# A change to a kernel

A Trainium2 kernel in raw Bass. Each change is traced through the code before it is run; then its result is given, and at the end why.

## The inputs

From the reference program:

~~~python
D_MODEL = 1024
BATCH = 1
SEQ = 512
DEPTH = 2
CHUNK = 64
Q_BLOCK = 128
PLE_DIM = 256
EPS = 1e-6
NEG_INF = -1e30
SGU_WIDTH = 512
SGU_GROUPS = 4
SGU_GROUP_DIM = SGU_WIDTH // SGU_GROUPS
SGU_BLOCK = 128
POOL_WINDOWS = (2, 4, 8, 16)
POOL_WIDTH = 512
POOL_GROUPS = len(POOL_WINDOWS)
POOL_GROUP_DIM = POOL_WIDTH // POOL_GROUPS
MLA_HEADS = 4
MLA_NOPE = 128
MLA_ROPE = 64
MLA_QK = MLA_NOPE + MLA_ROPE
MLA_V = 128
MLA_WIDTH = MLA_HEADS * MLA_V
MLA_Q_RANK = 256
MLA_KV_RANK = 128
ROPE_THETA = 10000.0
SB_HEADS = 4
SB_HEAD_DIM = 128
SB_WIDTH = SB_HEADS * SB_HEAD_DIM
N_BRANCH = 4
IN_SIZES = (SGU_WIDTH, SGU_WIDTH, SGU_WIDTH,
            POOL_WIDTH, POOL_WIDTH,
            MLA_Q_RANK, MLA_KV_RANK, MLA_ROPE, MLA_WIDTH,
            SB_WIDTH, SB_WIDTH, SB_WIDTH, SB_WIDTH,
            N_BRANCH * D_MODEL)
N_IN = sum(IN_SIZES)
kernel_name = 'hybrid_gated_parallel_streaming_block'
~~~

The reference program's inputs, by name, type and shape:

~~~text
x: float32 [1, 512, 1024]
p: float32 [2, 1, 512, 256]
positions: int32 [1, 512]
norm_g: float32 [2, 1024]
w_in: float32 [2, 1024, 9664]
ln_v_g: float32 [2, 512]
ln_v_b: float32 [2, 512]
sgu_w: float32 [2, 4, 128, 128]
sgu_b: float32 [2, 4, 128]
w_a_out: float32 [2, 512, 1024]
pool_w: float32 [2, 4, 128, 128]
pool_scale: float32 [2, 512]
w_b_out: float32 [2, 512, 1024]
cq_norm_g: float32 [2, 256]
w_uq: float32 [2, 256, 768]
ckv_norm_g: float32 [2, 128]
w_ukv: float32 [2, 128, 1024]
q_norm_g: float32 [2, 192]
k_norm_g: float32 [2, 192]
w_c_out: float32 [2, 512, 1024]
w_d_out: float32 [2, 512, 1024]
w_o: float32 [2, 1024, 1024]
w_ple: float32 [2, 256, 1024]
ple_norm_g: float32 [2, 1024]
w_ple_gate: float32 [2, 1024, 1024]
~~~

## The kernel

This version passes the check below. Parts that the changes do not touch are left out, as marked.

~~~python
from contextlib import ExitStack
import numpy as np
import concourse.bass as bass
from concourse import mybir
F32 = mybir.dt.float32
F32R = mybir.dt.float32r
BF16 = mybir.dt.bfloat16
I32 = mybir.dt.int32
ALU = mybir.AluOpType
ACT = mybir.ActivationFunctionType
AXIS_X = mybir.AxisListType.X
P = 128
D_MODEL, SEQ, DEPTH = 1024, 512, 2
KD = D_MODEL // P
TB = SEQ // P
G = 4
# ... lines 17 to 24 left out
PAD = 16
WIN = PAD + SEQ
# ... lines 27 to 34 left out
RING = 4
def chunk_order():
    names = [f"lat{i}" for i in range(4)] + [f"av{i}" for i in range(4)] + [f"bx{i}" for i in (3, 2, 1, 0)]
# ... lines 38 to 65 left out
CC, CONSTS = columns(("ident", P), ("ones", P), ("negtri", P), ("neg_i", P), ("mask_c", P), ("mask_d", P),
                     ("keep", 1), ("inv_edge", G * PAD), ("inv_win", G), ("freq", 1))
# ... lines 68 to 81 left out
def after(n):
    assert n >= 0
    return n + 1
# ... lines 85 to 90 left out
def build(nc, x_in, p_in, pos_in, w_in, par_in, rows_in, const_in, out):
    ctx = ExitStack()
    with ctx:
# ... lines 94 to 100 left out
        h_hi = sb("h_hi", [P, KD * SEQ], F32R)
        h_lo = sb("h_lo", [P, KD * SEQ], F32R)
        act_at = (nc.sbuf_base + 31) // 32 * 32
        sb("act", [P, 4 * WIDE])
        w_hi_t = [sb(f"w_hi{s}", [P, 8, P], F32R) for s in range(RING)]
# ... lines 106 to 110 left out
        edge = sb("edge", [P, G * PAD])
        cs_tok = sb("cs_tok", [P, TB, 2, HALF])
        gain_row = sb("gain_row", [P, 2, 2, HALF])
        q_cos = sb("q_cos", [P, TB, 2, HALF])
        q_sin = sb("q_sin", [P, TB, 2, HALF])
        par = sb("par", [P, DEPTH * PARAMS])
        small = sb("small", [P, SMALL])
        eps = sb("eps", [P, 1])
        gain_d = sb("gain_d", [P, 2 * ROPE])
        ring_at = (nc.sbuf_base - P + 255) // 256 * 256 + P
        sb("arena", [P, (RING * CH + ARENA + 256) // 4])
        arena_at = ring_at + RING * CH
        def at(name, offset, shape, dt=F32, base=arena_at):
            return nc.alloc_sbuf_tensor_at(name, shape, dt, offset=base + offset)
        w_raw_t = [at(f"w_raw{s}", s * CH, [P, 8, P], F32, ring_at) for s in range(RING)]
        w_lo_t = [at(f"w_lo{s}", s * CH, [P, 8, P], F32R, ring_at) for s in range(RING)]
        def plan(start, stop, *items):
            made, o = [], start * K
            for name, shape, dt in items:
                made.append(at(name, o, [P, *shape], dt))
                o += -(-int(np.prod(shape)) * 4 // 32) * 32
            assert o <= stop * K <= ARENA, (items, o)
            return made
        act_hi = at("act_hi", 0, [P, 2 * WIDE], F32R, act_at)
        act_lo = at("act_lo", 2 * WIDE * 4, [P, 2 * WIDE], F32R, act_at)
        pooled_t = at("pooled_t", 0, [P, WIDE], F32, act_at)
        sz_b = at("sz_b", 2 * WIDE * 4, [P, WIDE], F32, act_at)
        xb, trail_a, trail_b = plan(0, 13, ("xb", [G, WIN], F32), ("trail_a", [WIN], F32), ("trail_b", [WIN], F32))
        n_sq, n_acc, n_r = plan(24, 32, ("n_sq", [2, SEQ], F32), ("n_acc", [SEQ], F32), ("n_r", [SEQ], F32))
        n_hi, n_lo = plan(24, 28, ("n_hi", [SEQ], F32R), ("n_lo", [SEQ], F32R))
        cqn_hi, cqn_lo, ckvn_hi, ckvn_lo = plan(
            24, 36, ("cqn_hi", [2, SEQ], F32R), ("cqn_lo", [2, SEQ], F32R), ("ckvn_hi", [SEQ], F32R),
            ("ckvn_lo", [SEQ], F32R))
        vn_hi, vn_lo, rows, mix_off, ln_t = plan(
            36, 58, ("vn_hi", [TB, SEQ], F32R), ("vn_lo", [TB, SEQ], F32R), ("rows", [SEQ], F32),
            ("mix_off", [G, P], F32), ("ln_t", [P], F32))
        lat_t, krs, r_b, n_t, xh = plan(
            58, 79, ("lat_t", [TB, 3 * P], F32), ("krs", [TB, 2, HALF], F32), ("r_b", [SEQ], F32),
            ("n_t", [2, SEQ], F32), ("xh", [TB, SEQ], F32))
        (lat_sq,) = plan(71, 77, ("lat_sq", [TB, 3 * P], F32))
        hi_3, lo_3, hi_2 = plan(65, 71, *[(n, [SEQ], F32R) for n in ("pool_hi3", "pool_lo3", "pool_hi2")])
        lo_2, hi_1 = plan(79, 83, *[(n, [SEQ], F32R) for n in ("pool_lo2", "pool_hi1")])
        lo_1, hi_0, lo_0 = plan(58, 64, *[(n, [SEQ], F32R) for n in ("pool_lo1", "pool_hi0", "pool_lo0")])
        pool_hi, pool_lo = (hi_0, hi_1, hi_2, hi_3), (lo_0, lo_1, lo_2, lo_3)
        (krr,) = plan(83, 84, ("krr", [TB, 2, HALF], F32))
        pos_i, ang, turns, freq = plan(0, 7, ("pos_i", [SEQ], I32), ("ang", [SEQ], F32), ("turns", [SEQ], F32),
                                       ("freq", [G + 1], F32))
        (c_st,) = plan(16, 20, ("c_st", [CONSTS], F32))
        (cs_t,) = plan(22, 24, ("cs_t", [SEQ], F32))
        (merged,) = plan(0, 16, ("merged", [KD, SEQ], F32))
        (mix_t,) = plan(16, 24, ("mix_t", [G, SEQ], F32))
        kn_hi, kn_lo, qn_hi, qn_lo, kr_hi, kr_lo, qr_hi, qr_lo = plan(
            36, 60, *[(n, [PAIR, SEQ], F32R) for n in ("kn_hi", "kn_lo", "qn_hi", "qn_lo")],
            *[(n, [SEQ], F32R) for n in ("kr_hi", "kr_lo", "qr_hi", "qr_lo")])
        k_sq, q_sq = plan(36, 46, ("k_sq", [TB, PAIR, P], F32), ("q_sq", [TB, PAIR, QK], F32))
        k_tok, q_tok, k_rot, q_rot = plan(
            60, 72, ("k_tok", [TB, PAIR, P], F32), ("q_tok", [TB, PAIR, P], F32),
            ("k_rot", [TB, PAIR, 2, HALF], F32), ("q_rot", [TB, PAIR, 2, HALF], F32))
        prob, pt_hi, pt_lo, sz_c, th_b, tmp = plan(
            60, 83, ("prob", [TRI], F32), ("pt_hi", [TRI], F32R), ("pt_lo", [TRI], F32R), ("sz_c", [SEQ], F32),
            ("th_b", [2, SEQ], F32), ("tmp", [SEQ], F32))
        (q_swap,) = plan(81, 83, ("q_swap", [TB, PAIR, 2, HALF], F32))
        (k_swap,) = plan(13, 14, ("k_swap", [TB, 2, HALF], F32))
        d_hi, d_lo = plan(24, 40, ("d_hi", [WIDE], F32R), ("d_lo", [WIDE], F32R))
        dq_hi, dq_lo, dk_hi, dk_lo, z_s, sp, s_hi, s_lo, sz_a, sz_d = plan(
            40, 72, *[(n, [SEQ], F32R) for n in ("dq_hi", "dq_lo", "dk_hi", "dk_lo")],
            ("z_s", [TRI], F32), ("sp", [TRI], F32), ("s_hi", [TRI], F32R), ("s_lo", [TRI], F32R),
            *[(n, [SEQ], F32) for n in ("sz_a", "sz_d")])
        (past,) = plan(72, 77, ("past", [TRI], F32))
        m_hi, m_lo = plan(40, 72, ("m_hi", [KD, SEQ], F32R), ("m_lo", [KD, SEQ], F32R))
        (m_part,) = plan(72, 76, ("m_part", [2, SEQ], F32))
        (th,) = plan(77, 85, ("th", [4, SEQ], F32))
        (e,) = plan(0, 16, ("e", [KD, SEQ], F32))
        p_raw, p_hi = plan(16, 24, ("p_raw", [2, SEQ], F32), ("p_hi", [2, SEQ], F32R))
        (p_lo,) = plan(32, 36, ("p_lo", [2, SEQ], F32R))
        o_acc, o_sq, o_r, o_t = plan(72, 84, ("o_acc", [SEQ], F32), ("o_sq", [2, SEQ], F32), ("o_r", [SEQ], F32),
                                     ("o_t", [2, SEQ], F32))
        o_hi, o_lo = plan(80, 84, ("o_hi", [SEQ], F32R), ("o_lo", [SEQ], F32R))
        ps = ctx.enter_context(nc.psum_tensor("ps", [P, 8 * 512], F32))
        def bank(b, n=512):
            return ps[:, b * 512:b * 512 + n]
        def banks(b, n, width):
            return ps[:, b * 512:(b + n) * 512].rearrange("p (b c) -> p b c", b=n)[:, :, 0:width]
        def sem(name):
            return ctx.enter_context(nc.semaphore(name))
        def sems(names):
            return [sem(n) for n in names.split()]
        x_loaded = [sem(f"x_loaded{d}") for d in range(KD)]
        pos_loaded, par_loaded, const_loaded, rows_loaded, p_loaded, out_stored = sems(
            "pos_loaded par_loaded const_loaded rows_loaded p_loaded out_stored")
        first_hi_made, first_lo_made, last_half = sems("first_hi_made first_lo_made last_half")
        raw_loaded = [sem(f"raw_loaded{s}") for s in range(RING)]
        slot_done = [sem(f"slot_done{s}") for s in range(RING)]
        w_hi_made, w_lo_made, mix_lo_made, mix_hi_kept = sems("w_hi_made w_lo_made mix_lo_made mix_hi_kept")
        dve_step, act_step = sems("dve_step act_step")
        ones_made, consts_made, rope_args, rope_sines, cs_ready, cs_taken = sems(
            "ones_made consts_made rope_args rope_sines cs_ready cs_taken")
        hx_hi_made, hx_made, n_squared, n_summed, n_total, n_var, n_root, n_diag, rb_ready, rb_made = sems(
            "hx_hi_made hx_made n_squared n_summed n_total n_var n_root n_diag rb_ready rb_made")
        gain_diag, gain_ready, gain_taken, h_scaled, h_hi_made, h_made = sems(
            "gain_diag gain_ready gain_taken h_scaled h_hi_made h_made")
        lat_squared, lat_var, lat_root, lat_scaled, lat_taken, lat_ready, lat_hi_made, lat_made = sems(
# ... lines 213 to 219 stand in the diff
        k_ready, k_squared, q_squared, q_taken, qk_var, qk_root, k_made, q_rotated = sems(
            "k_ready k_squared q_squared q_taken qk_var qk_root k_made q_rotated")
        t_ready, t_hi_made, t_made = sems("t_ready t_hi_made t_made")
        s_ready, s_max, exp_made, p_made, pt_ready, pt_hi_made, pt_made, oc_ready, oc_gated, oc_hi_made, act_c_made = sems(
            "s_ready s_max exp_made p_made pt_ready pt_hi_made pt_made oc_ready oc_gated oc_hi_made act_c_made")
        gb_tanh, yb_ready, yb_taken, cz_tanh, cz_taken = sems("gb_tanh yb_ready yb_taken cz_tanh cz_taken")
        dv_hi_made, dv_made, dq_made, dk_hi_made, dk_made = sems("dv_hi_made dv_made dq_made dk_hi_made dk_made")
        z_ready, z_masked, z_log, past_made, a_exp, at_ready, a_made, a_split, od_ready, od_gated, od_hi_made, act_d_made = sems(
            "z_ready z_masked z_log past_made a_exp at_ready a_made a_split od_ready od_gated od_hi_made act_d_made")
        az_tanh, az_taken, a_gated, a_hi_made, act_a_made, dz_tanh, dz_taken = sems(
            "az_tanh az_taken a_gated a_hi_made act_a_made dz_tanh dz_taken")
        g_tanh, y_ready, y_taken, m_done = sems("g_tanh y_ready y_taken m_done")
        x_moved, ple_hx_made, o_squared, o_summed, o_split, o_total, o_root, o_inv, p_split = sems(
            "x_moved ple_hx_made o_squared o_summed o_split o_total o_root o_inv p_split")
        e_ready, e_taken, gate_scaled, gate_tanh, x_made = sems("e_ready e_taken gate_scaled gate_tanh x_made")
        block = ctx.enter_context(nc.Block())
        def col(l, name, i=0):
            c = l * PARAMS + PC[name].start + i
            return par[:, c:c + 1]
        def sm(name, i=None, n=1):
            s = SM[name]
            return small[:, s] if i is None else small[:, s.start + i:s.start + i + n]
        def by_head(t, block):
            return t.rearrange("p (h t c) -> p h t c", h=G, t=TB)[:, :, block, :]
        def tile(t, i, n=SEQ):
            return t[:, i * n:(i + 1) * n]
        def number(l, name):
            return l * CHUNKS + AT[name]
        def end_of(l, name):
            c = number(l, name)
            return slot_done[c % RING], c // RING + 1
        def done(l, name):
            return slot_done[number(l, name) % RING]
        def low_made(c):
            if 0 < c < RING:
                return first_lo_made, after(c)
            return w_lo_made, after(c - (RING - 1) if c else 0)
        def gathered(l, name):
# ... lines 258 to 263 left out
            whole = {"bx": lambda: S_BX[i], "bz": lambda: S_BZ[i], "cz": lambda: S_CZ[i], "gb": lambda: S_M1 + 3 * i,
# ... lines 265 to 303 left out
        def _(sync):
# ... lines 305 to 327 left out
            for l in range(DEPTH):
                for name in ORDER:
                    if name == ROWS_BY:
                        if l:
                            sync.wait_ge(*end_of(l - 1, "wo7"))
# ... lines 333 to 379 left out
        def _(pe):
# ... lines 381 to 384 left out
            def mm3(o, a_hi, a_lo, b_hi, b_lo, first=True, last=True, skip=False):
                pe.matmul(o, a_hi, b_hi, start=first, stop=False, skip_group_check=skip)
                pe.matmul(o, a_hi, b_lo, start=False, stop=False, skip_group_check=skip)
                return pe.matmul(o, a_lo, b_hi, start=False, stop=last, skip_group_check=skip)
            def project(l, name, b):
                w_hi, w_lo = chunk(l, name)
                for k in range(KD):
                    last = mm3(bank(b), w_hi[:, k, :], w_lo[:, k, :], tile(h_hi, k), tile(h_lo, k), k == 0,
                               k == KD - 1)
                last.then_inc(done(l, name), 1)
            def project_rows(l, name, i, hi, lo, b, n=SEQ, between=None):
                if number(l, name):
                    w_hi, w_lo = chunk(l, name)
                else:
                    w_hi, w_lo = w_hi_t[0], w_lo_t[0]
                v_hi = w_hi[:].rearrange("p (k s) c -> p k (s c)", k=2)
                v_lo = w_lo[:].rearrange("p (k s) c -> p k (s c)", k=2)
                for u in range(2):
# ... lines 403 to 412 left out
                    for t in range(TB):
# ... lines 414 to 416 left out
                        last = mm3(bank(b + t, n), hi[:, s], lo[:, s], v_hi[:, u, 0:n], v_lo[:, u, 0:n], k == 0,
# ... lines 418 to 431 left out
                pe.wait_ge(rows_loaded, (l + 1) * 32)
                pe.transpose(ps[:, 2 * 512 + P:2 * 512 + P + 2 * G], ln_t[0:2 * G, :], ident[0:2 * G, 0:2 * G])
                pe.matmul(bank(2, P), ones[:], gain_d[:], start=True, stop=True).then_inc(gain_ready, 1)
                if l == 0:
                    pe.wait_ge(rope_sines, after(0))
                    for t in range(TB):
                        last = pe.transpose(ps[:, 512 + t * P:512 + (t + 1) * P], tile(cs_t, t, P), ident[:])
                    last.then_inc(cs_ready, 1)
            def wake():
                pe.wait_ge(ones_made, after(0))
                for _ in range(18):
                    pe.matmul(ps[:, 7 * 512:7 * 512 + P], ones[:], ones[:], start=True, stop=True)
            def pool_product(l, g, b):
                w_hi, w_lo = w_hi_t[number(l, "vp") % RING], w_lo_t[number(l, "vp") % RING]
                pe.wait_ge(pool_made, after(l * G + 3 - g))
                last = mm3(bank(b), w_hi[:, G + g, :], w_lo[:, G + g, :], pool_hi[g][:], pool_lo[g][:])
                last.then_inc(done(l, "vp") if g == G - 1 else p_ready, 1)
            def front(l):
                hx_hi, hx_lo = act_hi, act_lo
                for i in range(4):
                    if i == 3 and l:
                        norm_sums(l)
                    project_rows(l, f"lat{i}", i, hx_hi, hx_lo, 0, LAT, norm_sums if i == 3 and l == 0 else None)
                pe.wait_ge(n_var, after(l))
                project_rows(l, "av0", 0, hx_hi, hx_lo, 4)
                project_rows(l, "av1", 1, hx_hi, hx_lo, 4)
                pe.wait_ge(n_diag, after(l))
                pe.wait_ge(lat_taken, after(l))
                pe.matmul(bank(0), ones_r[:], n_hi[:], start=True, stop=False)
                pe.matmul(bank(0), ones_r[:], n_lo[:], start=False, stop=True).then_inc(rb_ready, 1)
                project_rows(l, "av2", 2, hx_hi, hx_lo, 4)
                rope_rows(l)
                project_rows(l, "av3", 3, hx_hi, hx_lo, 4)
                pe.wait_ge(rb_made, after(l))
                pe.wait_ge(gain_taken, after(l))
# ... lines 467 to 475 stand in the diff
                    pe.wait_ge(ln_taken, after(l * TB + u))
                    for t in range(TB):
                        last = pe.transpose(ps[:, (4 + u) * 512 + t * P:(4 + u) * 512 + (t + 1) * P],
# ... lines 479 to 489 stand in the diff
                for g in range(G):
                    pe.wait_ge(v_made, after(l * TB + g))
                    pool_product(l, g, g)
                pe.wait_ge(lat_made, after(l * 3 + 2))
                project(l, "bz2", 6)
                w_hi, w_lo = chunk(l, "mix")
                pe.matmul(bank(5), ones_r[:], w_hi[:, 0:G, :], start=True, stop=False)
                pe.matmul(bank(5), ones_r[:], w_lo[:, 0:G, :], start=False, stop=True).then_inc(wsum_ready, 1)
                pe.wait_ge(ln_made, after(l * TB + TB - 1))
                for g in range(G):
                    pe.wait_ge(pooled, after(l * G + g))
                    for t in range(TB):
                        last = mm3(ps[:, g * 512 + t * P:g * 512 + (t + 1) * P], vn_hi[:, t, g * P:(g + 1) * P],
                                   vn_lo[:, t, g * P:(g + 1) * P], w_hi[:, g, :], w_lo[:, g, :])
                    last.then_inc(mix_ready if g < G - 1 else done(l, "mix"), 1)
                pe.wait_ge(off_made, after(l))
                project(l, "bz3", 5)
            def gate_b(l, d, b, before, n):
                pe.wait_ge(before, after(n))
                project(l, f"gb{d}", b)
            def branch_b(l, d, b, before, n):
                pe.wait_ge(before, after(n))
                if d % 2 == 0:
                    chunk(l, f"yb{d // 2}")
                s = number(l, f"yb{d // 2}") % RING
                for k in range(G):
                    if d == 0:
                        pe.wait_ge(act_b_made, after(l * G + k))
                    last = mm3(bank(b), w_hi_t[s][:, d % 2 * G + k, :], w_lo_t[s][:, d % 2 * G + k, :],
                               tile(act_hi, k), tile(act_lo, k), k == 0, k == G - 1)
                last.then_inc(done(l, f"yb{d // 2}") if d % 2 else yb_ready, 1)
            def scores(n):
                for h in range(PAIR):
                    for b in (3, 2, 0, 1):
                        s = 3 * h * 512 + ROW_AT[b]
                        keys = (b + 1) * P
                        mm3(ps[:, s:s + keys], qn_hi[:, h, b * P:keys], qn_lo[:, h, b * P:keys], kn_hi[:, h, 0:keys],
# ... lines 527 to 546 left out
            def attend(n, head, b):
                pe.wait_ge(pt_made, after(n))
                at_ = (G + head) * SEQ
                for kb in range(TB):
                    c = slice(COL_AT[kb], COL_AT[kb] + SEQ - kb * P)
                    v = slice(at_ + kb * P, at_ + (kb + 1) * P)
                    last = mm3(ps[:, b * 512 + kb * P:(b + 1) * 512], act_hi[:, v], act_lo[:, v], pt_hi[:, c], pt_lo[:, c],
                               kb == 0, kb == TB - 1)
                last.then_inc(oc_ready, 1)
            def pair_c(l, p):
                d, head, n, lp = 4 * p, PAIR * p, l * G + PAIR * p, l * 2 + p
                w_hi, w_lo = chunk(l, f"kq{p}")
                q_hi = w_hi[:].rearrange("p k c -> p (k c)")
                q_lo = w_lo[:].rearrange("p k c -> p (k c)")
# ... lines 561 to 564 left out
                for t in range(TB):
                    o = ps[:, kb * 512 + t * PAIR * P:kb * 512 + (t + 1) * PAIR * P]
                    last = mm3(o, tile(ckvn_hi, t, P), tile(ckvn_lo, t, P), q_hi[:, k_at], q_lo[:, k_at],
                               t % 2 == 0, True, True)
                last.then_inc(k_ready, 1)
                for t in range(TB):
# ... lines 571 to 577 left out
                    for k in range(2):
                        c = slice(k * PAIR * QK, (k + 1) * PAIR * QK)
                        last = mm3(bank(t, PAIR * QK), cqn_hi[:, k, t * P:(t + 1) * P], cqn_lo[:, k, t * P:(t + 1) * P],
# ... lines 581 to 620 left out
            def stick_scores(n):
                pe.wait_ge(dq_made, after(n))
                pe.wait_ge(dk_made, after(n))
                for b in (3, 2, 0, 1):
                    s, keys = ROW_AT[b], (b + 1) * P
                    last = mm3(ps[:, s:s + keys], tile(dq_hi, b, P), tile(dq_lo, b, P), dk_hi[:, 0:keys],
# ... lines 627 to 637 left out
            def stick_attend(n, head):
# ... lines 639 to 641 left out
                for kb in range(TB):
                    c = slice(COL_AT[kb], COL_AT[kb] + SEQ - kb * P)
                    v = slice(head * SEQ + kb * P, head * SEQ + (kb + 1) * P)
                    last = mm3(ps[:, 3 * 512 + kb * P:4 * 512], d_hi[:, v], d_lo[:, v], s_hi[:, c], s_lo[:, c],
                               kb == 0, kb == TB - 1)
                last.then_inc(od_ready, 1)
            def branch(l, name, first, hi, lo, at_, b, signal):
                s = number(l, name) % RING
                for k in range(G):
                    c = slice((at_ + k) * SEQ, (at_ + k + 1) * SEQ)
                    last = mm3(bank(b), w_hi_t[s][:, first + k, :], w_lo_t[s][:, first + k, :], hi[:, c], lo[:, c],
                               k == 0, k == G - 1)
                last.then_inc(signal, 1)
            def heads_d(l):
# ... lines 656 to 658 left out
                for i in range(4):
                    project_rows(l, f"dv{i}", i, h_hi, h_lo, 0)
# ... lines 661 to 716 left out
            def out_product(l, name, b, k, w):
                return mm3(bank(b), w[0][:, k, :], w[1][:, k, :], m_hi[:, k, :], m_lo[:, k, :], k == 0, k == KD - 1)
            def tail(l):
# ... lines 720 to 738 left out
                for d in range(KD):
                    if d % 4 == 0:
                        w_hi, w_lo = chunk(l, f"ple{d // 4}")
# ... lines 742 to 744 left out
                    mm3(bank(b), w_hi[:, d % 4 * 2, :], w_lo[:, d % 4 * 2, :], p_hi[:, 0, :], p_lo[:, 0, :], True,
                        False)
                    last = mm3(bank(b), w_hi[:, d % 4 * 2 + 1, :], w_lo[:, d % 4 * 2 + 1, :], p_hi[:, 1, :],
# ... lines 748 to 753 left out
                for d in range(KD):
# ... lines 755 to 760 left out
                    if l + 1 == DEPTH and d == KD - 1:
                        w_hi, w_lo = chunk(l, f"gate{d}")
                        for u, b in enumerate((7, 3)):
                            for k in range(KD):
                                c = slice(k * SEQ + u * SEQ // 2, k * SEQ + (u + 1) * SEQ // 2)
                                last = mm3(bank(b, SEQ // 2), w_hi[:, k, :], w_lo[:, k, :], h_hi[:, c], h_lo[:, c],
# ... lines 767 to 779 left out
        def _(act):
            made = [0]
            def weights_up_to(l, name, ahead=0):
                stop = min(number(l, name) + ahead + 1, DEPTH * CHUNKS)
                for c in range(made[0], stop):
                    s, n = c % RING, width(ORDER[c % CHUNKS])
                    act.wait_ge(raw_loaded[s], loaded_at[c])
                    act.activation(w_hi_t[s][:, 0:n, :], w_raw_t[s][:, 0:n, :], ACT.Copy).then_inc(w_hi_made, 1)
                made[0] = max(made[0], stop)
            def gained(l, d):
                act.activation(tile(act_hi, d), tile(x, d), ACT.Copy, scale=col(l, "norm", d)).then_inc(hx_hi_made, 1)
# ... lines 791 to 797 left out
            for d in range(KD):
# ... lines 799 to 801 left out
                else:
                    act.activation(tile(act_hi, 0), tile(x, 0), ACT.Copy, scale=col(0, "norm", 0)).then_inc(hx_hi_made, 1)
                    act.wait_ge(raw_loaded[0], loaded_at[0])
                    act.activation(w_hi_t[0][:, 0:4, :], w_raw_t[0][:, 0:4, :], ACT.Copy).then_inc(first_hi_made, 1)
                    act.activation(w_hi_t[0][:, 4:8, :], w_raw_t[0][:, 4:8, :], ACT.Copy).then_inc(w_hi_made, 1)
# ... lines 807 to 809 left out
                    weights_up_to(0, f"lat{d // 2 + 1}")
            def front(l):
                act.wait_ge(*end_of(l, "lat0"))
                weights_up_to(l, "lat3")
                act.wait_ge(*end_of(l, "lat1"))
                weights_up_to(l, "av0")
                act.wait_ge(*end_of(l, "lat2"))
                weights_up_to(l, "av1")
                act.wait_ge(n_var, after(l))
                act.activation(sm("root"), sm("v"), ACT.Sqrt).then_inc(n_root, 1)
                act.wait_ge(*end_of(l, "lat3"))
                for t in range(TB):
                    act.activation(lat_sq[:, t, 0:2 * P], bank(t, 2 * P), ACT.Square, accum_out=sm("lat_sum", t))
                    last = act.activation(lat_sq[:, t, 2 * P:3 * P], ps[:, t * 512 + 2 * P:t * 512 + 3 * P], ACT.Square,
                                          accum_out=sm("lat_sum", TB + t))
                last.then_inc(lat_squared, 1)
                weights_up_to(l, "av2")
                act.wait_ge(lat_var, after(l))
                act.activation(sm("lat_root"), sm("lat_sum"), ACT.Sqrt).then_inc(lat_root, 1)
                act.wait_ge(*end_of(l, "av0"))
                weights_up_to(l, "av3")
                act.wait_ge(*end_of(l, "av1"))
                weights_up_to(l, "bx3")
                act.wait_ge(rb_ready, after(l))
                act.activation(r_b[:], bank(0), ACT.Copy).then_inc(rb_made, 1)
                if l == 0:
                    act.wait_ge(rope_args, after(0))
                    act.activation(cs_t[:], turns[:], ACT.Sin).then_inc(act_step, 1)
                    act.wait_ge(act_step, 1)
                    act.activation(cs_t[HALF:ROPE, :], ang[HALF:ROPE, :], ACT.Sin).then_inc(rope_sines, 1)
                    act.wait_ge(rope_sines, after(0))
                for k in range(KD):
                    act.wait_ge(h_scaled, after(l * KD + k))
                    act.activation(tile(h_hi, k), n_t[:, k % 2, :], ACT.Copy).then_inc(h_hi_made, 1)
                    if k == 3:
                        act.wait_ge(*end_of(l, "av2"))
# ... lines 846 to 854 stand in the diff
                def pool_high(g):
                    act.wait_ge(trail_made, after(l * G + 3 - g))
                    act.activation(pool_hi[g][:], xb[:, g, PAD:WIN], ACT.Copy).then_inc(pool_hi_made, 1)
# ... lines 858 to 878 stand in the diff
                latents_high(2, cqn_hi[:, 1, :], col(l, "cq", 1))
                pool_high(1)
                def bz(g, b):
                    act.wait_ge(*end_of(l, f"bz{g}"))
                    act.activation(tile(sz_b, g), bank(b), ACT.Tanh, scale=0.5).then_inc(bz_tanh, 1)
                bz(0, 7)
                weights_up_to(l, "bz2")
                for t in range(TB):
                    act.wait_ge(v_ready, after(l * TB + t))
                    act.activation(by_head(act_hi[:, WIDE:2 * WIDE], t), bank(t).rearrange("p (h c) -> p h c", h=G),
                                   ACT.Copy).then_inc(v_hi_made, 1)
                pool_high(0)
                bz(1, 4)
                weights_up_to(l, "mix")
                for g in range(G):
                    if g < G - 1:
                        act.wait_ge(p_ready, after(l * (G - 1) + g))
                    else:
                        act.wait_ge(*end_of(l, "vp"))
                    act.activation(tile(pooled_t, g), bank(g), ACT.Copy, scale=sm("pool_gain", g)).then_inc(
                        pooled, 1)
                def b_high(g):
                    act.wait_ge(b_made, after(l * G + g))
                    act.activation(tile(act_hi, g), bank(BZ_BANKS[g]), ACT.Copy).then_inc(b_hi_made, 1)
                b_high(0)
                b_high(1)
                bz(2, 6)
                weights_up_to(l, "kq0")
                b_high(2)
                act.wait_ge(*end_of(l, "mix"))
                weights_up_to(l, "gb0")
                bz(3, 5)
                b_high(3)
                weights_up_to(l, "yb0")
            def gate_b(l, d, b):
                act.wait_ge(*end_of(l, f"gb{d}"))
# ... lines 915 to 927 left out
            def keys_high(n, h):
                act.wait_ge(pt_ready, after(n))
                sc = 3 * h * 512
                for a, b in PIECES:
                    act.activation(pt_hi[:, a:b], ps[:, sc + a:sc + b], ACT.Copy).then_inc(pt_hi_made, 1)
            def gate_c(l, head, b):
                act.wait_ge(*end_of(l, f"cz{head}"))
# ... lines 935 to 937 left out
            def out_high(n, head, b):
                act.wait_ge(oc_gated, after(n))
                act.activation(tile(act_hi, G + head), bank(b), ACT.Copy).then_inc(oc_hi_made, 1)
            def pair_c(l, p):
# ... lines 942 to 947 left out
                act.wait_ge(*end_of(l, kq))
# ... lines 949 to 952 left out
                for t in range(TB):
                    last = act.activation(q_tok[:, t], bank(t, PAIR * QK).rearrange("p (h c) -> p h c", h=PAIR)[:, :, 0:P],
                                          ACT.Copy)
# ... lines 956 to 963 left out
                for b, (o, gain) in enumerate(((kn_hi[:, 0], "kn"), (kn_hi[:, 1], "kn"), (kr_hi[:], None),
                                               (qn_hi[:, 0], "qn"), (qr_hi[:], None), (qn_hi[:, 1], "qn"))):
                    act.wait_ge(t_ready, after(lp * 6 + b))
                    act.activation(o, bank(b), ACT.Copy, scale=col(l, gain) if gain else 1.0).then_inc(t_hi_made, 1)
# ... lines 968 to 982 left out
            def key_d(l, head):
                act.wait_ge(*end_of(l, f"dk{head}"))
                act.activation(dk_hi[:], bank(5), ACT.Copy).then_inc(dk_hi_made, 1)
                weights_up_to(l, f"dk{head}", 3)
            def gate(l, name, i, b):
                act.wait_ge(*end_of(l, name))
# ... lines 989 to 992 left out
            def heads_d(l):
                for i in range(4):
                    act.wait_ge(*end_of(l, f"dv{i}"))
                    if i == 3:
                        for t in range(TB):
                            act.activation(by_head(d_hi[:], t), bank(t).rearrange("p (h c) -> p h c", h=G),
                                           ACT.Copy).then_inc(dv_hi_made, 1)
                    weights_up_to(l, f"dv{i}", 3)
                act.wait_ge(*end_of(l, "dq0"))
                weights_up_to(l, "dq0", 3)
                key_d(l, 0)
                act.wait_ge(*end_of(l, "au0"))
                weights_up_to(l, "au0", 3)
                for head in range(G):
# ... lines 1007 to 1019 left out
                    act.wait_ge(*end_of(l, f"az{head}"))
# ... lines 1021 to 1027 left out
                    if head < G - 1:
                        act.wait_ge(*end_of(l, f"dq{head + 1}"))
# ... lines 1030 to 1033 left out
                    act.activation(tile(act_hi, head), bank(6), ACT.Copy).then_inc(a_hi_made, 1)
# ... lines 1035 to 1039 left out
                    for a, b in PIECES:
                        act.activation(s_hi[:, a:b], ps[:, a:b], ACT.Copy).then_inc(a_made, 1)
                    act.wait_ge(*end_of(l, f"dz{head}"))
# ... lines 1043 to 1046 left out
                    if head < G - 1:
                        act.wait_ge(*end_of(l, f"au{head + 1}"))
                        weights_up_to(l, f"au{head + 1}", 3)
                    act.wait_ge(od_gated, after(n))
                    act.activation(tile(d_hi, head), bank(3), ACT.Copy).then_inc(od_hi_made, 1)
            def merge(l):
                uses, gates = 3, l * 3 * KD + 2
                for i in range(KD // 2):
# ... lines 1055 to 1058 left out
                    act.wait_ge(*end_of(l, f"yc{i}"))
                    weights_up_to(l, f"yc{i}", 3)
                    uses += 1
                    for u in range(2):
# ... lines 1063 to 1066 left out
                        act.wait_ge(*end_of(l, f"yad{d}"))
                        weights_up_to(l, f"yad{d}", 3)
            def tail(l):
# ... lines 1070 to 1076 left out
                for d in range(KD):
                    if d % 4 == 3:
                        act.wait_ge(*end_of(l, f"ple{d // 4}"))
                    else:
                        act.wait_ge(e_ready, after(l * (KD - 2) + d - d // 4))
                    act.activation(e[:, d, :], bank(4 + d % 2), ACT.Copy).then_inc(e_taken, 1)
# ... lines 1083 to 1109 left out
        def _(dve):
# ... lines 1111 to 1128 left out
            def constants_taken():
# ... lines 1130 to 1132 left out
                for g in range(G):
                    s = CC["inv_edge"].start + g * PAD
                    dve.tensor_scalar(tile(edge, g, PAD), c_st[:, s:s + PAD], float(2 << g), None, ALU.mult)
# ... lines 1136 to 1179 left out
            def front(l):
# ... lines 1181 to 1212 left out
                settle(dve.tensor_tensor(n_t[:, 0, 0:TB * ROPE], flat, flat, ALU.mult))
                settle(dve.tensor_reduce(sm("kr_sum"), n_t[:, 0, 0:TB * ROPE].rearrange("p (t c) -> p t c", t=TB),
                                         AXIS_X, ALU.add))
                if l == 0:
                    rope_arguments()
                dve.wait_ge(rb_made, after(l))
                for k in range(KD + 1):
                    if k < KD:
                        if k > 1:
                            dve.wait_ge(h_made, after(l * KD + k - 2))
                        dve.scalar_tensor_tensor(n_t[:, k % 2, :], tile(x, k), col(l, "norm", k), r_b[:], ALU.mult,
                                                 ALU.mult).then_inc(h_scaled, 1)
                    if k:
                        dve.wait_ge(h_hi_made, after(l * KD + k - 1))
                        low(tile(h_lo, k - 1), n_t[:, (k - 1) % 2, :], tile(h_hi, k - 1)).then_inc(h_made, 1)
                    if k == 3:
                        if l == 0:
                            dve.wait_ge(cs_ready, after(0))
                            dve.tensor_copy(cs_tok[:].rearrange("p t a c -> p t (a c)"),
                                            bank(1).rearrange("p (t c) -> p t c", t=TB)[:, :, 0:ROPE])
                        dve.wait_ge(gain_ready, after(l))
                        dve.tensor_copy(sm("ln_col"), ps[:, 2 * 512 + P:2 * 512 + P + 2 * G])
                        dve.tensor_copy(gain_row[:].rearrange("p q a c -> p (q a c)"), bank(2, P)).then_inc(
                            gain_taken, 1)
                dve.wait_ge(*end_of(l, "av3"))
                for t in range(TB):
                    last = dve.bn_stats(sm("bn", 6 * t, 6), bank(4 + t))
                settle(last)
                for t in range(TB):
                    last = dve.bn_aggr(sm("mv", 2 * t, 2), sm("bn", 6 * t, 6))
                settle(last)
                mv = sm("mv").rearrange("p (t u) -> p t u", u=2)
                dve.tensor_tensor(sm("ln_root"), mv[:, :, 1], sm("eps_v"), ALU.add).then_inc(ln_var, 1)
                dve.wait_ge(ln_root, after(l))
                settle(dve.reciprocal(sm("ln_inv"), sm("ln_root")))
# ... lines 1248 to 1256 stand in the diff
                        cur = o
                    settle(dve.tensor_tensor(cur[:, PAD:2 * PAD], cur[:, PAD:2 * PAD], tile(edge, g, PAD), ALU.mult))
                    dve.scalar_tensor_tensor(xb[:, g, PAD:WIN], cur[:, PAD:WIN], 1.0 / w, xb[:, g, PAD:WIN], ALU.mult,
                                             ALU.subtract).then_inc(trail_made, 1)
                    dve.wait_ge(trail_made, after(l * G + 3 - g))
                def pool_split(g):
                    dve.wait_ge(pool_hi_made, after(l * G + 3 - g))
                    low(pool_lo[g][:], xb[:, g, PAD:WIN], pool_hi[g][:]).then_inc(pool_made, 1)
                def norm_low(t):
                    dve.wait_ge(vn_hi_made, after(l * TB + t))
                    low(vn_lo[:, t, :], xh[:, t, :], vn_hi[:, t, :]).then_inc(ln_made, 1)
                def latents_low(u, o, h, gain):
# ... lines 1269 to 1279 stand in the diff
                latents_low(2, cqn_lo[:, 1, :], cqn_hi[:, 1, :], col(l, "cq", 1))
                pool_split(2)
                trail(0)
                def rope_tables():
                    dve.wait_ge(h_made, after(l * KD + KD - 1))
                    cos = cs_tok[:, :, 0, :]
                    sin = cs_tok[:, :, 1, :]
                    full, part = [P, TB, 2, HALF], [P, TB, HALF]
                    dve.tensor_tensor(q_cos[:], over(cos, full, 2), over(gain_row[:, 0], full, 1), ALU.mult)
                    dve.tensor_tensor(q_sin[:, :, 0, :], sin, over(gain_row[:, 0, 0], part, 1), ALU.mult)
                    dve.scalar_tensor_tensor(q_sin[:, :, 1, :], sin, -1.0, over(gain_row[:, 0, 1], part, 1), ALU.mult,
                                             ALU.mult)
                    settle(dve.tensor_tensor(krs[:], krs[:], over(gain_row[:, 1], full, 1), ALU.mult))
                    dve.tensor_tensor(krr[:], krs[:], over(cos, full, 2), ALU.mult)
                    dve.tensor_tensor(k_swap[:, :, 1, :], krs[:, :, 0, :], sin, ALU.mult)
                    settle(dve.scalar_tensor_tensor(k_swap[:, :, 0, :], krs[:, :, 1, :], -1.0, sin, ALU.mult, ALU.mult))
                    dve.tensor_tensor(krr[:], krr[:], k_swap[:], ALU.add).then_inc(krr_made, 1)
                    dve.wait_ge(krr_made, after(l))
                def gate_z(g):
                    dve.wait_ge(bz_tanh, after(l * G + g))
                    o = bank(BZ_BANKS[g])
                    settle(dve.scalar_tensor_tensor(o, tile(sz_b, g), 1.0, o, ALU.add, ALU.mult))
                def gate_p(g):
                    dve.wait_ge(pooled, after(l * G + g))
                    o = bank(BZ_BANKS[g])
                    dve.tensor_tensor(o, o, tile(pooled_t, g), ALU.mult).then_inc(b_made, 1)
                def b_low(g):
                    dve.wait_ge(b_hi_made, after(l * G + g))
                    low(tile(act_lo, g), bank(BZ_BANKS[g]), tile(act_hi, g)).then_inc(act_b_made, 1)
                for t in range(TB):
                    dve.wait_ge(v_hi_made, after(l * TB + t))
                    low(by_head(act_lo[:, WIDE:2 * WIDE], t), bank(t).rearrange("p (h c) -> p h c", h=G),
                        by_head(act_hi[:, WIDE:2 * WIDE], t)).then_inc(v_made, 1)
                pool_split(1)
                pool_split(0)
# ... lines 1315 to 1334 left out
                for g in range(G):
                    if g < G - 1:
                        dve.wait_ge(mix_ready, after(l * (G - 1) + g))
                    else:
                        dve.wait_ge(*end_of(l, "mix"))
# ... lines 1340 to 1346 left out
            def branch_b(l, d, b):
                dve.wait_ge(gb_tanh, after(l * KD + d))
                if d % 2:
                    dve.wait_ge(*end_of(l, f"yb{d // 2}"))
# ... lines 1351 to 1447 left out
            def query_d(l, head):
                dve.wait_ge(*end_of(l, f"dq{head}"))
# ... lines 1450 to 1454 left out
            def heads_d(l):
# ... lines 1456 to 1461 left out
                for head in range(G):
# ... lines 1463 to 1483 left out
                    dve.wait_ge(*end_of(l, f"au{head}"))
# ... lines 1485 to 1501 left out
            def merge(l):
# ... lines 1503 to 1508 left out
                for i in range(KD // 2):
                    at_ = [MERGE_BANKS[(12 * i + u) % 8] for u in range(12)]
                    for u in range(2):
                        d = 2 * i + u
                        if u:
                            dve.wait_ge(*end_of(l, f"yc{i}"))
# ... lines 1515 to 1518 left out
                    for u in range(2):
# ... lines 1520 to 1523 left out
                        dve.wait_ge(*end_of(l, f"yad{d}"))
# ... lines 1525 to 1528 left out
            def tail(l):
                n0 = l * KD
                for d in range(KD):
                    dve.wait_ge(*end_of(l, f"wo{d}"))
                    dve.tensor_tensor(tile(x, d), tile(x, d), bank(d % 4), ALU.add).then_inc(x_moved, 1)
                    dve.wait_ge(x_moved, after(n0 + d))
                    settle(dve.tensor_scalar(tile(h_hi, d), tile(x, d), col(l, "ple", d), None, ALU.mult))
                    gained_low(tile(h_lo, d), tile(x, d), col(l, "ple", d), tile(h_hi, d)).then_inc(ple_hx_made, 1)
# ... lines 1537 to 1560 left out
                def last_tile(d):
                    for u, b in enumerate((7, 3)):
                        c = slice(u * SEQ // 2, (u + 1) * SEQ // 2)
                        t, to, from_e = o_t[:, d % 2, c], tile(x, d)[:, c], e[:, d, c]
                        if u:
                            dve.wait_ge(*end_of(l, f"gate{d}"))
# ... lines 1567 to 1573 left out
                for d in range(KD + 2):
# ... lines 1575 to 1577 left out
                    if d < KD:
                        dve.wait_ge(*end_of(l, f"gate{d}"))
# ... lines 1580 to 1634 left out
def constants():
    row, col = np.arange(P)[:, None], np.arange(P)[None, :]
    t = np.arange(PAD)
# ... lines 1638 to 1676 left out
~~~

## The check

Each version is built for the chip and then run in the instruction-level simulator with its race detector on. The run must end, and the outputs must be finite and agree with the reference within bounds. A version can fail by a data race, a semaphore race, a deadlock, NaN or inf, wrong values, a read of memory that it has not written, or a refusal by the build. The simulator fills memory that was never written with NaN and refuses most reads of bytes that still belong to an earlier tile.

## Change 1, to the kernel above

~~~diff
--- before.py
+++ after.py
@@ -213,7 +213,7 @@
             "lat_squared lat_var lat_root lat_scaled lat_taken lat_ready lat_hi_made lat_made")
         ln_var, ln_root, ln_taken, vn_hi_made, ln_made, wsum_ready, off_made = sems(
             "ln_var ln_root ln_taken vn_hi_made ln_made wsum_ready off_made")
-        bx_copied, trail_made, v_ready, v_hi_made, v_made = sems("bx_copied trail_made v_ready v_hi_made v_made")
+        bx_scaled, trail_made, v_ready, v_hi_made, v_made = sems("bx_scaled trail_made v_ready v_hi_made v_made")
         pool_hi_made, pool_made, p_ready, pooled, bz_tanh, b_made, b_hi_made, act_b_made = sems(
             "pool_hi_made pool_made p_ready pooled bz_tanh b_made b_hi_made act_b_made")
         mix_ready, mix_taken, krr_made = sems("mix_ready mix_taken krr_made")
@@ -467,9 +467,7 @@
                 for i in (3, 2, 1, 0):
                     w_hi, w_lo = chunk(l, f"bx{i}")
                     for k in range(KD):
-                        if i == 3:
-                            pe.wait_ge(h_made, after(l * KD + k))
-                        last = mm3(bank(i), w_hi[:, k, :], w_lo[:, k, :], tile(h_hi, k), tile(h_lo, k), k == 0,
+                        last = mm3(bank(i), w_hi[:, k, :], w_lo[:, k, :], tile(hx_hi, k), tile(hx_lo, k), k == 0,
                                    k == KD - 1)
                     last.then_inc(done(l, f"bx{i}"), 1)
                 for u, part in enumerate((2, 0, 1)):
@@ -479,11 +477,12 @@
                                             lat_t[:, t, part * P:(part + 1) * P], ident[:])
                     last.then_inc(lat_ready, 1)
                 pe.wait_ge(ln_taken, after(l * TB + 3))
+                pe.wait_ge(h_made, after(l * KD + KD - 1))
                 project(l, "bz0", 7)
                 w_hi, w_lo = chunk(l, "vp")
                 pe.wait_ge(lat_made, after(l * 3))
                 for t in range(TB):
-                    pe.wait_ge(bx_copied, after(l * G + 3 - t))
+                    pe.wait_ge(bx_scaled, after(l * G + 3 - t))
                     mm3(bank(t), tile(ckvn_hi, t, P), tile(ckvn_lo, t, P), w_hi[:, 0:G, :],
                         w_lo[:, 0:G, :]).then_inc(v_ready, 1)
                 project(l, "bz1", 4)
@@ -846,9 +845,6 @@
                         weights_up_to(l, "bx2")
                 act.wait_ge(*end_of(l, "av3"))
                 weights_up_to(l, "bx1")
-                def copied(g):
-                    act.wait_ge(*end_of(l, f"bx{g}"))
-                    act.activation(xb[:, g, PAD:WIN], bank(g), ACT.Copy).then_inc(bx_copied, 1)
                 def norm_high(t):
                     act.wait_ge(ln_taken, after(l * TB + t))
                     act.activation(vn_hi[:, t, :], xh[:, t, :], ACT.Copy).then_inc(vn_hi_made, 1)
@@ -858,21 +854,21 @@
                 def latents_high(u, o, gain):
                     act.wait_ge(lat_ready, after(l * 3 + u))
                     act.activation(o, bank(4 + u), ACT.Copy, scale=gain).then_inc(lat_hi_made, 1)
-                copied(3)
+                act.wait_ge(*end_of(l, "bx3"))
                 weights_up_to(l, "bx0")
                 act.wait_ge(ln_var, after(l))
                 act.activation(sm("ln_root"), sm("ln_root"), ACT.Sqrt).then_inc(ln_root, 1)
-                copied(2)
+                act.wait_ge(*end_of(l, "bx2"))
                 weights_up_to(l, "bz0")
                 norm_high(0)
                 norm_high(1)
                 pool_high(3)
-                copied(1)
+                act.wait_ge(*end_of(l, "bx1"))
                 weights_up_to(l, "vp")
                 norm_high(2)
                 norm_high(3)
                 pool_high(2)
-                copied(0)
+                act.wait_ge(*end_of(l, "bx0"))
                 weights_up_to(l, "bz1")
                 latents_high(0, ckvn_hi[:], col(l, "ckv"))
                 latents_high(1, cqn_hi[:, 0, :], col(l, "cq", 0))
@@ -1248,9 +1244,12 @@
                 for t in range(TB):
                     dve.tensor_scalar(xh[:, t, :], bank(4 + t), sm("mv", 2 * t), sm("ln_inv", t), ALU.subtract,
                                       ALU.mult).then_inc(ln_taken, 1)
+                def scaled(g):
+                    dve.wait_ge(*end_of(l, f"bx{g}"))
+                    dve.tensor_tensor(xb[:, g, PAD:WIN], bank(g), r_b[:], ALU.mult).then_inc(bx_scaled, 1)
                 def trail(g):
                     w, cur = 2 << g, xb[:, g, :]
-                    dve.wait_ge(bx_copied, after(l * G + 3 - g))
+                    dve.wait_ge(bx_scaled, after(l * G + 3 - g))
                     for s in range(g + 1):
                         o, a, shift = (trail_a, trail_b)[s % 2], PAD - (w - (2 << s)), 1 << s
                         settle(dve.tensor_tensor(o[:, a:WIN], cur[:, a:WIN], cur[:, a - shift:WIN - shift], ALU.add))
@@ -1269,11 +1268,15 @@
                     dve.wait_ge(lat_hi_made, after(l * 3 + u))
                     gained_low(o, bank(4 + u), gain, h).then_inc(lat_made, 1)
                 settle(dve.memset(xb[:, :, 0:PAD], 0.0))
+                scaled(3)
                 trail(3)
+                scaled(2)
                 trail(2)
                 pool_split(3)
                 norm_low(0)
                 norm_low(1)
+                scaled(1)
+                scaled(0)
                 latents_low(0, ckvn_lo[:], ckvn_hi[:], col(l, "ckv"))
                 trail(1)
                 latents_low(1, cqn_lo[:, 0, :], cqn_hi[:, 0, :], col(l, "cq", 0))
~~~

### Trace

1. Hunks in order.
   - Semaphore `bx_copied` becomes `bx_scaled`.
   - PE: the bx products read `hx_hi`/`hx_lo` (`act_hi`/`act_lo`) instead of `h_hi`/`h_lo`. The per-k `h_made` wait goes.
   - PE: one full `h_made` wait is placed before `project(l, "bz0", 7)`. The vp products wait on `bx_scaled`.
   - ACT: `copied` is deleted (PSUM banks 0-3 to `xb`). Its `end_of` waits stay.
   - DVE: new `scaled(g)` reads `bank(g)` and `r_b` and writes `xb[:, g, PAD:WIN]`. `trail` waits on `bx_scaled`.
   - DVE order becomes memset, scaled 3, trail 3, scaled 2, trail 2, pool_split 3, norm_low 0 and 1, scaled 1, scaled 0, latents_low 0, trail 1.

2. Arithmetic. `hx_hi` comes from `tile(x, d)` times `col(l, "norm", d)`. The old operand h is `tile(x, k)` times `col(l, "norm", k)` times `r_b`. `r_b` varies along the 512 token columns and is the same for each contraction index within a column, so it can be applied after the sum. `bank(g)` is [channels, tokens] and `r_b` is [P, SEQ], so shapes match. The intended result equals the old one.

3. Are the hx bytes still intact when bx reads them? `act_hi` holds eight tiles of 512 and `act_lo` eight more. Later writers include `sz_b` (over `act_lo`), written by `bz(0, 7)` after `end_of(l, "bz0")`; the v split into `act_hi[:, WIDE:]` and `act_lo[:, WIDE:]`, after `v_ready`; and `pooled_t` (over `act_hi`), after `p_ready` or, for group 3, the end of vp. All three follow bx in PE program order, and the Trainium skill's TensorE page says matmuls start and complete in program order. Writers of hx precede the lat products, which already read all of it. This closes.

4. Semaphore counts for l = 0. `scaled` runs 3, 2, 1, 0, giving counts 1, 2, 3, 4. PE at t = 0 waits `after(3)` = 4, which is scaled(0), reader of bank 0. At t = 3 it waits 1, scaled(3), reader of bank 3. `trail(1)` waits `after(2)` = 3, already met. For l = 1 the base is 4: counts 5 to 8. Only DVE increments this semaphore. Closed.

5. PSUM banks 0-3 before bx. Bank 0 was read by ACT into `r_b`; PE waits `rb_made`. Banks 1 and 2 were read by DVE before the `gain_taken` increment; PE waits `gain_taken`. The lat data in banks 0-3 were released by `lat_taken`. So starting bx without `h_made` writes no bank still being read, on the printed lines. Operand legality: `tensor_tensor` has one PSUM input and one SBUF input and an fp32 SBUF output, which the PSUM page allows for VectorE.

6. Deadlock? DVE in scaled(0) waits for bx0, whose weights ACT makes after `end_of(l, "bx3")`. Before that ACT waits only on `ln_var` and earlier items. DVE `pool_split(3)` needs `pool_high(3)`, which needs bx2, `ln_taken` and trail(3), all reachable. PE bx itself waits on nothing from scaled. `latents_low(0)` needs ACT past `pool_high(2)`, which needs trail(2), earlier on DVE. No cycle appears.

7. New read of `r_b`: do its bytes live long enough? Formerly its last printed reader was the h loop. Place it: `plan(58, 79)` has `lat_t` 4*384*4 = 6144 bytes (58K to 64K), `krs` 4*2*32*4 = 1024 (64K to 65K), `r_b` 512*4 = 2048 (65K to 67K), `n_t` 4096 (67K to 71K), `xh` 8192 (71K to 79K). The sum 6+1+2+4+8 = 21 fits the 58-79 range, so the layout is exact. Next, `hi_3, lo_3, hi_2 = plan(65, 71, ...)` with three 2048-byte tiles: `pool_hi3` 65K to 67K, `pool_lo3` 67K to 69K, `pool_hi2` 69K to 71K. `pool_hi3` is exactly `r_b`.

8. Who writes `pool_hi3`, and when? ACT `pool_high(3)`: `act.wait_ge(trail_made, after(l * G + 3 - g))`, that is count 1 at l = 0, then `act.activation(pool_hi[g][:], xb[:, g, PAD:WIN], ACT.Copy)`. Count 1 comes from DVE trail(3). After trail(3), DVE goes on to `scaled(2)`, reading `r_b`, then trail(2), then pool_split(3).

9. Is the read in `scaled(2)` ordered before that ACT write? ACT's waits before `pool_high(3)` are bx3 and bx2 ends, `ln_var`, weight loads, `ln_taken` for 0 and 1, and `trail_made` >= 1. The DVE increments among them precede `scaled(2)`. ACT waits on no `bx_scaled`, and PE's bx2 end comes from the producer, not the reader. The opposite direction: `scaled(2)` waits `end_of(l, "bx2")` only, so it does not wait for the ACT write either. The two accesses to 65K-67K are unordered: DVE reads `r_b`, ACT writes `pool_hi3`. Could the bz0 weight load imply an order? It depends on its slot's earlier products and the raw load; the sync lines are left out, but printed chunk order gives no path from `scaled(2)`.

10. The later scales. `pool_split(3)` waits `pool_hi_made` for g = 3 and precedes `scaled(1)` and `scaled(0)` on DVE. So those two certainly read `pool_hi3` contents in place of `r_b`, in an ordered way. On a chip, groups 1 and 0 would come out finite but wrong at both layers. `pool_split(3)` also writes `pool_lo3` over `n_t`, but not over `r_b`.

11. Only scaled(3) is safe: it precedes trail(3), which gates `pool_high(3)`. The `rb_made` wait orders the original write of `r_b` before it.

12. Ranking. Two faults share one cause, `r_b` outliving its place. The unordered pair of `scaled(2)` and `pool_high(3)` is met first in program order, and the race detector judges ordering rather than luck. The wrong scale in `scaled(1)` and `scaled(0)` is certain, but comes later. The forecast is a data race on the 2 KiB at 65K of the arena.

Verdict before the run: it fails with a data race (chance of passing: 3 in 100).

### Result

The version failed with a data race.

~~~text
RaceCondition: Single-core race (core 0)
READ(r_b_80) without proper synchronization with prior op WRITE(pool_hi3_84) which is Activation instruction #60, but this READ is only synchronized with Activation instructions through #56.
Prior Instruction I-8589 : ACT Activation wait:S[trail_made]>=1 out=[dt.float32r@pool_hi3_84_set:[[512, 128], [1, 512]]] in=[dt.float32@xb_61_set+1600:[[2112, 128], [1, 512]], 0, 1, 0] func=ActivationFunctionType.Copy  update:S[pool_hi_made]++1
Current Instruction I-10302 : DVE TensorTensor wait:S[slot_done1]>=3 out=[dt.float32@xb_61_set+1072:[[2112, 128], [1, 512]]] in=[dt.float32@ps_set+1024:[[4096, 128], [1, 512]], dt.float32@r_b_80_set:[[512, 128], [1, 512]]] op=AluOpType.mult  update:S[bx_scaled]++1
~~~

## Trying a fix

Step 9 found it: I-10302 is `scaled(2)` (`ps_set+1024` is bank 2, `xb_61_set+1072` is group 2) reading `r_b_80`; I-8589 is `pool_high(3)` writing `pool_hi3_84`. All four scales, step 10's included, must precede `trail(3)`, whose `trail_made` releases that write.

~~~diff
--- before.py
+++ after.py
@@ -1270,12 +1270,12 @@
                 settle(dve.memset(xb[:, :, 0:PAD], 0.0))
                 scaled(3)
+                scaled(2)
+                scaled(1)
+                scaled(0)
                 trail(3)
-                scaled(2)
                 trail(2)
                 pool_split(3)
                 norm_low(0)
                 norm_low(1)
-                scaled(1)
-                scaled(0)
                 latents_low(0, ckvn_lo[:], ckvn_hi[:], col(l, "ckv"))
                 trail(1)
~~~

Every `r_b` read now precedes the `trail_made` count that releases `pool_high(3)`. Counts of `bx_scaled` stay 1 to 4 per layer. The new risk is deadlock: DVE waits for bx0 before any trail, but ACT makes bx0's weights after bx3's end and before `pool_high(3)`, and PE's bx products wait on no trail. Likely the left-out weight code adds no such wait. The arena layout is unchanged; a hidden second fault is the remaining doubt. Chance of passing: 88 in 100.

The patched version passed the check.

The pass confirms that no `r_b` read races with `pool_high(3)`; the patched version was not run on a chip. It cures the fault, for `scaled(1)` and `scaled(0)` too, and gives up overlap: `trail(3)` and `trail(2)` now wait for bx0's end. "must precede `trail(3)`" is too strong: an ACT wait on `bx_scaled` with the scales before `pool_split(3)` would also do. The forecast's view of left-out weight code was a guess.

## Why change 1 failed

The rule comes from the message and the code: a reused buffer may be written only after its last reader. Here a wait must order the two, since the reader is on DVE and the writer on ACT. Before the change the last printed read of `r_b` was the `h_scaled` loop on DVE, ahead of the `trail_made` increment that admits `pool_high(3)`.

A chip would be harmed (not run): `pool_split(3)` waits for `pool_hi_made` before `scaled(1)` and `scaled(0)`, so both multiply by `pool_hi3` on any schedule.

The trace in hindsight. The forecast was right. Steps 7 to 9 decided it. Step 6 is false in saying that, before making bx0 weights, "ACT waits only on `ln_var` and earlier items": `weights_up_to(l, "bx0")` stands before the `ln_var` wait. Its conclusion is unaffected, and the patched version relies on it, since DVE there waits for bx0 before any trail. Step 9 set aside the left-out sync lines; the message settles that doubt, since it shows the read synchronised with ACT only up to a point before the write, and the write done first. The second fault, in step 10, was not reached by the run.

To carry over. When a change moves a read of a buffer to a later point, look up its bytes in the overlay plan and check that every later tile placed there is written only after the new last read, ordered by a wait or an explicit drain.
